# A change to a kernel

A Trainium2 kernel in Tile. Each change is traced through the code before it is run; then its result is given, and at the end why.

## The inputs

From the reference program:

~~~python
D_MODEL = 1024
BATCH = 1
SEQ = 1024
DEPTH = 1
CHUNK = 64
Q_BLOCK = 128
ATT_WIDTH = D_MODEL // 2
N_DIFF_HEADS = 4
DIFF_HEAD_DIM = ATT_WIDTH // (2 * N_DIFF_HEADS)
GMLP_WIDTH = D_MODEL - ATT_WIDTH
N_GMLP_GROUPS = 4
GMLP_GROUP_DIM = GMLP_WIDTH // N_GMLP_GROUPS
GMLP_CHUNK = 128
IN_WIDTH = 3 * ATT_WIDTH + 2 * GMLP_WIDTH
D_FF = 2816
CONV_WIDTH = 3
ROPE_THETA = 10000.0
LN_EPS = 1e-5
DEEPNORM_ALPHA = (2 * DEPTH) ** 0.25
DEEPNORM_BETA = (8 * DEPTH) ** -0.25
kernel_name = "hybrid_diffattn_gmlp_convffn_deepnorm"
_first_inputs = setup_inputs
_narrow_inputs = setup_inputs
~~~

The reference program's inputs, by name, type and shape:

~~~text
x: float32 [1, 1024, 1024]
w_in: float32 [1, 1024, 2560]
lambda_q1: float32 [1, 64]
lambda_k1: float32 [1, 64]
lambda_q2: float32 [1, 64]
lambda_k2: float32 [1, 64]
subln_g: float32 [1, 128]
gmlp_ln_g: float32 [1, 512]
gmlp_ln_b: float32 [1, 512]
w_spatial: float32 [1, 4, 128, 128]
b_spatial: float32 [1, 4, 128]
w_out: float32 [1, 1024, 1024]
ln1_g: float32 [1, 1024]
ln1_b: float32 [1, 1024]
w_gate: float32 [1, 1024, 2816]
w_up: float32 [1, 1024, 2816]
conv_w: float32 [1, 3, 2816]
conv_b: float32 [1, 2816]
w_down: float32 [1, 2816, 1024]
ln2_g: float32 [1, 1024]
ln2_b: float32 [1, 1024]
~~~

## The kernel

This version passes the check below.

~~~python
import math
from contextlib import ExitStack
import concourse.bass as bass
import concourse.tile as tile
from concourse import mybir
from concourse.masks import make_identity
from concourse._compat import with_exitstack
F32 = mybir.dt.float32
F32R = mybir.dt.float32r
BF16 = mybir.dt.bfloat16
AF = mybir.ActivationFunctionType
ALU = mybir.AluOpType
AX = mybir.AxisListType
P = 128
S = 1024
D = 1024
DFF = 2816
NK = D // P
NT = S // P
NF = DFF // P
H = 4
DV = 128
ATT = 512
EPS = 1e-5
ALPHA = 2.0 ** 0.25
LAMBDA_INIT = 0.8 - 0.6 * math.exp(-0.3 * 0)
QSCALE = 0.125
NEG = -1.0e30
G = 2
@with_exitstack
def hybrid_layer_kernel(
    ctx: ExitStack,
    tc: tile.TileContext,
    xT: bass.AP,
    x: bass.AP,
    w_vz: bass.AP,
    w_qk: bass.AP,
    lams: bass.AP,
    subln_g: bass.AP,
    gln_g: bass.AP,
    gln_b: bass.AP,
    w_sT: bass.AP,
    b_sT: bass.AP,
    w_out: bass.AP,
    ln1_g: bass.AP,
    ln1_b: bass.AP,
    w_gate: bass.AP,
    w_up: bass.AP,
    conv_w: bass.AP,
    conv_b: bass.AP,
    w_down: bass.AP,
    ln2_g: bass.AP,
    ln2_b: bass.AP,
    cos_t: bass.AP,
    sin_t: bass.AP,
    out: bass.AP,
):
    nc = tc.nc
    V = nc.vector
    A = nc.scalar
    PE = nc.tensor
    GP = nc.gpsimd
    def release(pool):
        pool.release()
    const = ctx.enter_context(tc.tile_pool(name="const", bufs=1))
    ypool = ctx.enter_context(tc.tile_pool(name="ypool", bufs=8))
    xpool = ctx.enter_context(tc.tile_pool(name="xpool", bufs=20, side="right"))
    ps1p = ctx.enter_context(tc.tile_pool(name="ps1p", bufs=4, space=bass.MemoryType.PSUM))
    ps2p = ctx.enter_context(tc.tile_pool(name="ps2p", bufs=2, space=bass.MemoryType.PSUM))
    uid = [0]
    def nm(s):
        uid[0] += 1
        return f"{s}{uid[0]}"
    def ps1():
        return ps1p.tile([P, 512], F32, tag="ps1", name=nm("ps1_"))
    def ps2():
        return ps2p.tile([P, 2, 512], F32, tag="ps2", name=nm("ps2_"))
    def xslot(shape, name, dt=F32R):
        return xpool.tile(shape, dt, tag="xs", name=nm(name))
    def yslot(shape, name):
        return ypool.tile(shape, F32, tag="ys", name=nm(name))
    def bc_row(ap, n):
        return ap.rearrange("(o n) -> o n", o=1).broadcast_to([P, n])
    def split(hi, lo, src, lo_eng=None):
        A.activation(hi, src, AF.Copy)
        (lo_eng or V).tensor_tensor(lo, src, hi.bitcast(F32), op=ALU.subtract)
    def mm3(po, lhs, rhs, start, stop):
        (lh, ll), (rh, rl) = lhs, rhs
        PE.matmul(po, lhsT=lh, rhs=rh, start=start, stop=False)
        PE.matmul(po, lhsT=lh, rhs=rl, start=False, stop=False)
        PE.matmul(po, lhsT=ll, rhs=rh, start=False, stop=stop)
    ident = const.tile([P, P], F32, name="ident")
    ones = const.tile([P, P], F32, name="ones")
    mhalf = const.tile([P, 16], F32, name="mhalf")
    m_l = const.tile([P, P], BF16, name="m_l")
    m_r = const.tile([P, 64], BF16, name="m_r")
    lam4 = const.tile([P, 4, 64], F32, name="lam4")
    nlam = const.tile([P, 1], F32, name="nlam")
    sg = const.tile([P, 1], F32, name="sg")
    cw = const.tile([P, NF, 3], F32, name="cw")
    cb = const.tile([P, NF], F32, name="cb")
    zp = tc.alloc_tile_pool(name="zp", bufs=1)
    xt = []
    zw = {}
    def load_x(k):
        raw = zp.tile([P, S], F32, tag="xraw", name=nm("xraw"), bufs=3)
        t = (xslot([P, S], "xh"), xslot([P, S], "xl"))
        n = 2 if k == 0 else 1
        for j in range(n):
            c = slice(j * S // n, (j + 1) * S // n)
            A.dma_start(raw[:, c], xT[k * P : (k + 1) * P, c])
            split(t[0][:, c], t[1][:, c], raw[:, c])
        xt.append(t)
    def load_zw(c, k):
        raw = zp.tile([P, 512], F32, tag="zraw", name=nm("zraw"), bufs=3)
        nc.sync.dma_start(raw, w_vz[k * P : (k + 1) * P, c * 512 : (c + 1) * 512])
        t = zp.tile([P, 2, 512], F32R, tag="zw", name=nm("zw"), bufs=12)
        split(t[:, 0], t[:, 1], raw)
        zw[c, k] = (t[:, 0], t[:, 1])
    def xtok(k, t):
        return tuple(a[:, t * P : (t + 1) * P] for a in xt[k])
    for k in range(NK):
        load_zw(1, k)
        load_x(k)
        if k == 0:
            make_identity(nc, ident)
            V.memset(ones, 1.0)
            V.memset(mhalf, -0.5)
            GP.memset(m_l, 0.0)
            GP.memset(m_l[0:1, 0:64], 1.0)
            GP.memset(m_r, 0.0)
            GP.memset(m_r[0:1, :], NEG)
    glg = zp.tile([P, ATT], F32, name="glg")
    glb = zp.tile([P, ATT], F32, name="glb")
    wsr = zp.tile([P, H, P], F32, name="wsr")
    ws = zp.tile([P, 2, H, P], F32R, name="ws")
    bs = zp.tile([P, H], F32, name="bs")
    GP.dma_start(glg, bc_row(gln_g, ATT))
    GP.dma_start(glb, bc_row(gln_b, ATT))
    GP.dma_start(wsr, w_sT)
    GP.dma_start(bs, b_sT)
    GP.dma_start(lam4, lams.rearrange("(o a) b -> o a b", o=1).broadcast_to([P, 4, 64]))
    GP.dma_start(sg, subln_g)
    GP.dma_start(cw, conv_w)
    GP.dma_start(cb, conv_b)
    GP.affine_select(
        wsr, wsr, pattern=[[0, H], [1, P]], compare_op=ALU.is_ge, fill=0.0, base=0, channel_multiplier=-1
    )
    split(ws[:, 0], ws[:, 1], wsr)
    def proj_tok(c, evac):
        pts = [ps1() for _ in range(4)]
        for k in range(NK):
            for t in range(4):
                mm3(pts[t], xtok(k, t), zw[c, k], k == 0, k == NK - 1)
        for t in range(4):
            evac(t, pts[t])
        for t in range(4, NT, 2):
            pt = ps2()
            for j in range(2):
                for k in range(NK):
                    mm3(pt[:, j], xtok(k, t + j), zw[c, k], k == 0, k == NK - 1)
                evac(t + j, pt[:, j])
    ub = [yslot([P, 2, ATT], "ub") for _ in range(4)]
    def evac_u(t, pt):
        A.activation(ub[t // 2][:, t % 2, :], pt, AF.Gelu)
    proj_tok(1, evac_u)
    for k in range(NK):
        load_zw(2, k)
    vg = {}
    def evac_vg(t, pt):
        cs, tt = t // 4, t % 4
        g32 = zp.tile([P, H, P], F32, tag="g32", name=nm("g32"), bufs=3)
        A.activation(g32, pt.rearrange("p (g d) -> p g d", g=H), AF.Gelu)
        st = zp.tile([P, H, 6], F32, tag="st", name=nm("st"), bufs=2)
        mv = zp.tile([P, H, 2], F32, tag="mv", name=nm("mv"), bufs=2)
        rs = zp.tile([P, H], F32, tag="rs", name=nm("rs"), bufs=2)
        for g in range(H):
            V.bn_stats(st[:, g, :], g32[:, g, :])
        for g in range(H):
            V.bn_aggr(mv[:, g, :], st[:, g, :])
        V.tensor_scalar(rs, mv[:, :, 1], EPS, None, op0=ALU.add)
        GP.tensor_tensor(rs, rs, mhalf[:, 0:H], op=ALU.pow)
        for g in range(H):
            V.tensor_scalar(
                g32[:, g, :], g32[:, g, :], mv[:, g, 0:1], rs[:, g : g + 1], op0=ALU.subtract, op1=ALU.mult
            )
        gf = g32.rearrange("p g d -> p (g d)")
        V.tensor_tensor(gf, gf, glg, op=ALU.mult)
        V.tensor_tensor(gf, gf, glb, op=ALU.add)
        if tt == 0:
            for gp in range(2):
                vg[cs, gp] = (xslot([P, 4, 256], "vgh"), xslot([P, 4, 256], "vgl"))
        for gp in range(2):
            hi, lo = vg[cs, gp]
            split(hi[:, tt, :], lo[:, tt, :], gf[:, gp * 256 : (gp + 1) * 256])
        if tt == 3:
            gate(cs)
    def gate(cs):
        for g in range(H):
            pt = ps1()
            po = pt.rearrange("p (c d) -> p c d", c=4)
            rhs = tuple(a[:, :, (g % 2) * P : (g % 2 + 1) * P] for a in vg[cs, g // 2])
            mm3(po, (ws[:, 0, g, :], ws[:, 1, g, :]), rhs, True, True)
            for j in range(2):
                u = ub[cs * 2 + j][:, :, g * P : (g + 1) * P]
                V.scalar_tensor_tensor(
                    u, po[:, 2 * j : 2 * j + 2, :], bs[:, g : g + 1], u, op0=ALU.add, op1=ALU.mult
                )
    proj_tok(2, evac_vg)
    for k in range(NK):
        load_zw(0, k)
    vr = [yslot([P, 2, ATT], "vr") for _ in range(4)]
    def evac_v(t, pt):
        (A.copy if t % 2 else V.tensor_copy)(vr[t // 2][:, t % 2, :], pt)
    proj_tok(0, evac_v)
    release(zp)
    stk = tc.alloc_tile_pool(name="stk", bufs=11, reuse_waits="tile")
    qp = tc.alloc_tile_pool(name="qp", bufs=1, reuse_waits="tile")
    cos_s = qp.tile([P, S], F32, name="cos_s")
    sin_s = qp.tile([P, S], F32, name="sin_s")
    nc.sync.dma_start(cos_s, cos_t)
    nc.sync.dma_start(sin_s, sin_t)
    nstk = [0]
    def stack(name):
        nstk[0] += 1
        if nstk[0] <= 11:
            return stk.tile([P, S], F32R, tag="stk", name=nm(name))
        return xslot([P, S], name)
    stacks = []
    LOW, HIGH = slice(0, 64), slice(64, 128)
    def rope(pt, cols):
        t1 = qp.tile([P, 512], F32, tag="t1", name=nm("t1"), bufs=3)
        t2 = qp.tile([P, 512], F32, tag="t2", name=nm("t2"), bufs=3)
        V.tensor_tensor(t1, pt, cos_s[:, cols], op=ALU.mult)
        for b in range(0, P, 64):
            lo, hi = slice(b, b + 32), slice(b + 32, b + 64)
            V.tensor_tensor(t2[lo], pt[hi], sin_s[hi, cols], op=ALU.mult)
            V.tensor_tensor(t2[hi], pt[lo], sin_s[lo, cols], op=ALU.mult)
        GP.tensor_tensor(t1, t1, t2, op=ALU.add)
        return t1
    def sub(out_, a, b):
        V.tensor_tensor(out_, a, b.bitcast(F32), op=ALU.subtract)
    for h in range(H):
        wt = []
        for e in (h, H + h):
            raw = qp.tile([P, NK, P], F32, tag="qraw", name=nm("qraw"), bufs=2)
            nc.sync.dma_start(raw, w_qk[e])
            w = qp.tile([P, 2, NK, P], F32R, tag="qw", name=nm("qw"), bufs=2)
            split(w[:, 0], w[:, 1], raw)
            wt.append(w)
        q0, q1, k0, k1, kl = (stack(n) for n in ("qs0_", "qs1_", "kh0_", "kh1_", "kl"))
        stacks.append((q0, q1, k0, k1, kl))
        for sel in range(2):
            for half in range(2):
                cols = slice(half * 512, (half + 1) * 512)
                pt = ps1()
                for k in range(NK):
                    w = wt[sel]
                    mm3(pt, (w[:, 0, k], w[:, 1, k]), tuple(a[:, cols] for a in xt[k]), k == 0, k == NK - 1)
                r = rope(pt, cols)
                if sel == 0:
                    A.copy(q0[LOW, cols], r[LOW])
                    A.copy(q1[HIGH, cols], r[HIGH])
                    sub(q0[HIGH, cols], r[LOW], q0[LOW, cols])
                    sub(q1[LOW, cols], r[HIGH], q1[HIGH, cols])
                else:
                    A.copy(k0[LOW, cols], r[LOW])
                    A.copy(k1[HIGH, cols], r[HIGH])
                    A.copy(k0[HIGH, cols], r[LOW])
                    A.copy(k1[LOW, cols], r[HIGH])
                    sub(kl[LOW, cols], r[LOW], k0[LOW, cols])
                    sub(kl[HIGH, cols], r[HIGH], k1[HIGH, cols])
    release(qp)
    ap = tc.alloc_tile_pool(name="ap", bufs=1, reuse_waits="tile")
    lt = ap.tile([P, 64], F32, name="lt")
    ls = ap.tile([P, 2], F32, name="ls")
    for j in range(2):
        V.tensor_tensor(lt, lam4[:, 2 * j, :], lam4[:, 2 * j + 1, :], op=ALU.mult)
        V.tensor_reduce(ls[:, j : j + 1], lt, axis=AX.X, op=ALU.add)
    A.activation(ls, ls, AF.Exp)
    V.tensor_tensor(nlam, ls[:, 1:2], ls[:, 0:1], op=ALU.subtract)
    V.tensor_scalar(nlam, nlam, LAMBDA_INIT, None, op0=ALU.subtract)
    V.tensor_scalar(sg, sg, 1.0 - LAMBDA_INIT, None, op0=ALU.mult)
    oT = {}
    def softmax_block(h, qb, sm):
        q0, q1, k0, k1, kl = stacks[h]
        L = (qb + 1) * P
        nb = 1 if L <= 512 else 2
        n = L // nb
        nn = max(n, 256)
        qc = slice(qb * P, (qb + 1) * P)
        mx = ap.tile([P, 2], F32, tag="mx", name=nm("mx"), bufs=4)
        ps = []
        for j, (qs, kh, rows) in enumerate(((q0, k0, LOW), (q1, k1, HIGH))):
            sc = ps2()
            for b in range(nb):
                kc = slice(b * n, b * n + nn)
                last = b == nb - 1
                PE.matmul(sc[:, b, 0:nn], lhsT=qs[:, qc], rhs=kh[:, kc], start=True, stop=False)
                if last:
                    PE.matmul(sc[:, b, n - 64 : n], lhsT=m_l, rhs=m_r, start=False, stop=False)
                PE.matmul(sc[:, b, 0:nn], lhsT=qs[rows, qc], rhs=kl[rows, kc], start=False, stop=True)
            V.tensor_reduce(mx[:, j : j + 1], sc[:, 0:nb, 0:n], axis=AX.XY, op=ALU.max)
            V.tensor_scalar(mx[:, j : j + 1], mx[:, j : j + 1], -QSCALE, None, op0=ALU.mult)
            p = ap.tile([P, S], F32, tag=f"p{j}", name=nm(f"p{j}_"), bufs=2)
            A.activation(
                p[:, 0:L].rearrange("p (b n) -> p b n", b=nb),
                sc[:, 0:nb, 0:n],
                AF.Exp,
                bias=mx[:, j : j + 1],
                scale=QSCALE,
                accum_out=sm[:, j : j + 1],
            )
            ps.append(p)
        nr = ap.tile([P, 1], F32, tag="nr", name=nm("nr"), bufs=4)
        V.reciprocal(nr, sm[:, 1:2])
        V.tensor_scalar(nr, nr, sm[:, 0:1], nlam[:, 0:1], op0=ALU.mult, op1=ALU.mult)
        a = ps[0]
        V.scalar_tensor_tensor(a[:, 0:L], ps[1][:, 0:L], nr[:, 0:1], ps[0][:, 0:L], op0=ALU.mult, op1=ALU.add)
        return a
    def attend(h, i, a, sm, vh, vl):
        nkt = 2 * i + 2
        po = ps1()
        for kg in range(nkt // 2):
            hi = ap.tile([P, 2, 2, P], F32R, tag="ath", name=nm("ath"), bufs=5)
            lo = ap.tile([P, 2, 2, P], F32R, tag="atl", name=nm("atl"), bufs=5)
            pt = ps1().rearrange("p (k j q) -> p k j q", k=2, j=2)
            full = kg < i
            for kk in range(2):
                kt = 2 * kg + kk
                for j in range(2):
                    if full or j >= kk:
                        PE.transpose(pt[:, kk, j, :], a[j][:, kt * P : (kt + 1) * P], ident)
            if full:
                split(hi, lo, pt)
            else:
                split(hi[:, 0], lo[:, 0], pt[:, 0])
                split(hi[:, 1, 1], lo[:, 1, 1], pt[:, 1, 1])
                GP.memset(hi[:, 1, 0].bitcast(F32), 0.0)
                GP.memset(lo[:, 1, 0].bitcast(F32), 0.0)
            for kk in range(2):
                kt = 2 * kg + kk
                mm3(po[:, 0:256], (vh[:, kt, :], vl[:, kt, :]), (hi[:, kk], lo[:, kk]), kt == 0, kt == nkt - 1)
        o = ap.tile([P, 256], F32, tag="o", name=nm("o"), bufs=2)
        sq = ap.tile([P, 256], F32, tag="sq", name=nm("sq"), bufs=2)
        A.copy(o, po[:, 0:256])
        A.activation(sq, po[:, 0:256], AF.Square)
        pq = ps1()
        for j in range(2):
            PE.matmul(pq[:, j : j + 1], lhsT=sq[:, j * P : (j + 1) * P], rhs=ones[:, 0:1], start=True, stop=True)
        rs = ap.tile([P, 2], F32, tag="rs", name=nm("rs"), bufs=4)
        s0 = sm[:, :, 0]
        V.scalar_tensor_tensor(rs, s0, EPS, s0, op0=ALU.mult, op1=ALU.mult)
        V.scalar_tensor_tensor(rs, pq[:, 0:2], 1.0 / DV, rs, op0=ALU.mult, op1=ALU.add)
        GP.tensor_tensor(rs, rs, mhalf[:, 0:2], op=ALU.pow)
        dg = ap.tile([P, 2, P], F32, tag="dg", name=nm("dg"), bufs=2)
        for j in range(2):
            GP.tensor_scalar(dg[:, j, :], ident, rs[:, j : j + 1], None, op0=ALU.mult)
        pb = ps1()
        PE.matmul(pb[:, 0:256], lhsT=ones, rhs=dg.rearrange("p j q -> p (j q)"), start=True, stop=True)
        V.scalar_tensor_tensor(o, o, sg[:, 0:1], pb[:, 0:256], op0=ALU.mult, op1=ALU.mult)
        half = i // 2
        if i % 2 == 0:
            oT[h, half] = xslot([P, 2, 512], "oT")
        t = oT[h, half]
        c = slice((i % 2) * 256, (i % 2 + 1) * 256)
        split(t[:, 0, c], t[:, 1, c], o, lo_eng=GP)
    pend = None
    for h in range(H):
        vh, vl = xslot([P, NT, DV], "vh"), xslot([P, NT, DV], "vl")
        for j in range(4):
            split(
                vh[:, 2 * j : 2 * j + 2, :], vl[:, 2 * j : 2 * j + 2, :], vr[j][:, :, h * DV : (h + 1) * DV], lo_eng=GP
            )
        for i in range(4):
            sm = ap.tile([P, 2, 2], F32, tag="sm", name=nm("sm"), bufs=4)
            a = [softmax_block(h, 2 * i + j, sm[:, j, :]) for j in range(2)]
            if pend is not None:
                attend(*pend)
            pend = (h, i, a, sm, vh, vl)
    attend(*pend)
    release(ap)
    release(stk)
    op = tc.alloc_tile_pool(name="op", bufs=1, reuse_waits="tile")
    obT = {}
    for half in range(2):
        for g in range(H):
            t = op.tile([P, 2, 512], F32R, tag="obT", name=nm("obT"), bufs=8)
            pt = ps1()
            for c in range(4):
                cc = half * 4 + c
                PE.transpose(pt[:, c * P : (c + 1) * P], ub[cc // 2][:, cc % 2, g * P : (g + 1) * P], ident)
            split(t[:, 0], t[:, 1], pt)
            obT[g, half] = t
    def load_row(pool, ap_, name):
        t = pool.tile([P, D], F32, name=name)
        GP.dma_start(t, bc_row(ap_, D))
        return t
    g1 = load_row(op, ln1_g, "g1")
    b1 = load_row(op, ln1_b, "b1")
    x1 = []
    stats = []
    x1T = {}
    def lnorm(pool, r, st, o, g, b):
        mv = pool.tile([P, 2], F32, tag="mv", name=nm("mv"), bufs=3)
        V.bn_aggr(mv, st)
        rs = pool.tile([P, 1], F32, tag="rs", name=nm("rs"), bufs=3)
        V.tensor_scalar(rs, mv[:, 1:2], EPS, None, op0=ALU.add)
        GP.tensor_tensor(rs, rs, mhalf[:, 0:1], op=ALU.pow)
        for c in (slice(0, 512), slice(512, 1024)):
            V.tensor_scalar(o[:, c], r[:, c], mv[:, 0:1], rs[:, 0:1], op0=ALU.subtract, op1=ALU.mult)
            V.tensor_tensor(o[:, c], o[:, c], g[:, c], op=ALU.mult)
            V.tensor_tensor(o[:, c], o[:, c], b[:, c], op=ALU.add)
    for c in range(2):
        cols = slice(c * 512, (c + 1) * 512)
        wo = {}
        for e in (4, 5, 6, 7, 0, 1, 2, 3):
            raw = op.tile([P, 512], F32, tag="oraw", name=nm("oraw"), bufs=3)
            nc.sync.dma_start(raw, w_out[e * P : (e + 1) * P, cols])
            w = op.tile([P, 2, 512], F32R, tag="ow", name=nm("ow"), bufs=8)
            split(w[:, 0], w[:, 1], raw)
            wo[e] = (w[:, 0], w[:, 1])
        for t in range(NT):
            xn = op.tile([P, 512], F32, tag="xn", name=nm("xn"), bufs=3)
            A.dma_start(xn, x[t * P : (t + 1) * P, cols])
            pt = ps1()
            tk = slice((t % 4) * P, (t % 4 + 1) * P)
            for n, e in enumerate((4, 5, 6, 7, 0, 1, 2, 3)):
                src = oT[e, t // 4] if e < 4 else obT[e - 4, t // 4]
                mm3(pt, (src[:, 0, tk], src[:, 1, tk]), wo[e], n == 0, n == 7)
            if c == 0:
                x1.append(yslot([P, D], "x1"))
                stats.append(op.tile([P, 2, 6], F32, tag="stt", name=nm("stt"), bufs=8))
            V.scalar_tensor_tensor(x1[t][:, cols], xn, ALPHA, pt, op0=ALU.mult, op1=ALU.add)
            V.bn_stats(stats[t][:, c, :], x1[t][:, cols])
            if c == 0:
                continue
            lnorm(op, x1[t], stats[t], x1[t], g1, b1)
            half = t // 4
            if t % 4 == 0:
                for ep in range(4):
                    x1T[half, ep] = (xslot([P, 2, 512], "x1h"), xslot([P, 2, 512], "x1l"))
            for eg in range(2):
                pt = ps1().rearrange("p (e q) -> p e q", e=4)
                for e in range(4):
                    PE.transpose(pt[:, e, :], x1[t][:, (eg * 4 + e) * P : (eg * 4 + e + 1) * P], ident)
                for k in range(2):
                    hi, lo = x1T[half, eg * 2 + k]
                    split(hi[:, :, tk], lo[:, :, tk], pt[:, 2 * k : 2 * k + 2, :])
    release(op)
    fp = tc.alloc_tile_pool(name="fp", bufs=1, reuse_waits="tile")
    g2 = load_row(fp, ln2_g, "g2")
    b2 = load_row(fp, ln2_b, "b2")
    def load_gu(w, f):
        raw = fp.tile([P, NK, P], F32, tag="raw", name=nm("raw"), bufs=3)
        nc.sync.dma_start(raw, w[f])
        t = fp.tile([P, 2, NK, P], F32R, tag="gu", name=nm("gu"), bufs=3)
        split(t[:, 0], t[:, 1], raw)
        return t
    def up_gate(f):
        res = []
        for w in (w_gate, w_up):
            wt = load_gu(w, f)
            pt = ps2()
            for half in range(2):
                for k in range(NK):
                    rhs = tuple(a[:, k % 2, :] for a in x1T[half, k // 2])
                    mm3(pt[:, half], (wt[:, 0, k], wt[:, 1, k]), rhs, k == 0, k == NK - 1)
            res.append(pt.rearrange("p a b -> p (a b)"))
        pg, pu = res
        c = fp.tile([P, S], F32, tag="c", name=nm("c"), bufs=3)
        A.activation(c, pg, AF.Identity, scale=cw[:, f, 2:3], bias=cb[:, f : f + 1])
        V.scalar_tensor_tensor(c[:, 1:S], pg[:, 0 : S - 1], cw[:, f, 1:2], c[:, 1:S], op0=ALU.mult, op1=ALU.add)
        V.scalar_tensor_tensor(c[:, 2:S], pg[:, 0 : S - 2], cw[:, f, 0:1], c[:, 2:S], op0=ALU.mult, op1=ALU.add)
        A.activation(c, c, AF.Silu)
        V.tensor_tensor(c, c, pu, op=ALU.mult)
        yh, yl = xslot([P, S], "yh"), xslot([P, S], "yl")
        split(yh, yl, c)
        raw = fp.tile([P, D], F32, tag="raw", name=nm("raw"), bufs=3)
        nc.sync.dma_start(raw, w_down[f * P : (f + 1) * P, :])
        wd = fp.tile([P, 2, D], F32R, tag="wd", name=nm("wd"), bufs=3)
        split(wd[:, 0], wd[:, 1], raw)
        return (yh, yl), wd
    def down(first, grp, last):
        for t in range(NT):
            tk = slice(t * P, (t + 1) * P)
            st = None
            if last:
                st = fp.tile([P, 2, 6], F32, tag="st", name=nm("st"), bufs=3)
            for c in range(2):
                cols = slice(c * 512, (c + 1) * 512)
                pt = ps1()
                for n, ((yh, yl), wd) in enumerate(grp):
                    mm3(pt, (yh[:, tk], yl[:, tk]), (wd[:, 0, cols], wd[:, 1, cols]), n == 0, n == len(grp) - 1)
                acc = x1[t][:, cols]
                if first:
                    V.scalar_tensor_tensor(acc, acc, ALPHA, pt, op0=ALU.mult, op1=ALU.add)
                else:
                    V.tensor_tensor(acc, acc, pt, op=ALU.add)
                if last:
                    V.bn_stats(st[:, c, :], acc)
            if last:
                o = fp.tile([P, D], F32, tag="o", name=nm("o"), bufs=1)
                lnorm(fp, x1[t], st, o, g2, b2)
                nc.sync.dma_start(out[tk, :], o)
    pend = None
    cur = []
    for f in range(NF):
        cur.append(up_gate(f))
        if pend is not None:
            down(*pend)
            pend = None
        if len(cur) == G or f == NF - 1:
            pend = (f < G, cur, f == NF - 1)
            cur = []
    down(*pend)
    release(fp)
def kernel(**inputs):
    import numpy as np
    import concourse.bacc as _bacc
    from concourse.bass_utils import run_bass_kernel_spmd as _run
    def lay(a):
        return np.ascontiguousarray(a)
    v = {n: np.asarray(a) for n, a in inputs.items()}
    x = v["x"][0]
    w_in = v["w_in"][0]
    def tiles(w, n):
        return lay(w.reshape(NK, P, n, P).transpose(2, 1, 0, 3))
    half = 32
    e = np.arange(0, 64, 2, dtype=np.float32) / np.float32(64)
    inv = np.float32(1.0) / np.power(10000.0, e.astype(np.float64)).astype(np.float32)
    ang = (np.arange(S, dtype=np.float32)[None, :] * inv[:, None]).astype(np.float64)
    cos = np.cos(ang).astype(np.float32)
    sin = np.sin(ang).astype(np.float32)
    arrays = {
        "xT": lay(x.T),
        "x": lay(x),
        "w_vz": lay(w_in[:, 1024:]),
        "w_qk": tiles(w_in[:, :1024], 8),
        "lams": lay(np.concatenate([v["lambda_q1"], v["lambda_k1"], v["lambda_q2"], v["lambda_k2"]], axis=0)),
        "subln_g": lay(v["subln_g"][0].reshape(P, 1)),
        "gln_g": lay(v["gmlp_ln_g"][0]),
        "gln_b": lay(v["gmlp_ln_b"][0]),
        "w_sT": lay(v["w_spatial"][0].transpose(2, 0, 1)),
        "b_sT": lay(v["b_spatial"][0].T),
        "w_out": lay(v["w_out"][0]),
        "ln1_g": lay(v["ln1_g"][0]),
        "ln1_b": lay(v["ln1_b"][0]),
        "w_gate": tiles(v["w_gate"][0], NF),
        "w_up": tiles(v["w_up"][0], NF),
        "conv_w": lay(v["conv_w"][0].reshape(3, NF, P).transpose(2, 1, 0)),
        "conv_b": lay(v["conv_b"][0].reshape(NF, P).T),
        "w_down": lay(v["w_down"][0]),
        "ln2_g": lay(v["ln2_g"][0]),
        "ln2_b": lay(v["ln2_b"][0]),
        "cos_t": lay(np.concatenate([cos] * 4, axis=0)),
        "sin_t": lay(np.concatenate([sin, -sin] * 2, axis=0)),
    }
    nc = _bacc.Bacc("TRN2", target_bir_lowering=False, num_devices=1)
    args = [nc.dram_tensor(n, a.shape, F32, kind="ExternalInput").ap() for n, a in arrays.items()]
    args.append(nc.dram_tensor("out", (S, D), F32, kind="ExternalOutput").ap())
    with tile.TileContext(nc) as tc:
        hybrid_layer_kernel(tc, *args)
    r = _run(nc, [arrays], core_ids=[0])
    return np.asarray(r.results[0]["out"]).reshape(1, S, D)
~~~

## The check

Each version is built for the chip and then run in the instruction-level simulator with its race detector on. The run must end, and the outputs must be finite and agree with the reference within bounds. A version can fail by a data race, a semaphore race, a deadlock, NaN or inf, wrong values, a read of memory that it has not written, or a refusal by the build. The simulator fills memory that was never written with NaN and refuses most reads of bytes that still belong to an earlier tile. Tile gives a tile its slot at its first write; tiles of one tag take their slots in the order in which the code first writes them, while other ready work may be reordered; a deadlock over slots is found when the kernel is built.

## Change 1, to the kernel above

~~~diff
--- before.py
+++ after.py
@@ -27,6 +27,7 @@
 QSCALE = 0.125
 NEG = -1.0e30
 G = 2
+EV = ("AA", "AA")
 @with_exitstack
 def hybrid_layer_kernel(
     ctx: ExitStack,
@@ -65,16 +66,24 @@
     const = ctx.enter_context(tc.tile_pool(name="const", bufs=1))
     ypool = ctx.enter_context(tc.tile_pool(name="ypool", bufs=8))
     xpool = ctx.enter_context(tc.tile_pool(name="xpool", bufs=20, side="right"))
-    ps1p = ctx.enter_context(tc.tile_pool(name="ps1p", bufs=4, space=bass.MemoryType.PSUM))
-    ps2p = ctx.enter_context(tc.tile_pool(name="ps2p", bufs=2, space=bass.MemoryType.PSUM))
     uid = [0]
     def nm(s):
         uid[0] += 1
         return f"{s}{uid[0]}"
+    psum = []
+    def open_psum(n1, n2):
+        for p in reversed(psum):
+            p.release()
+        psum[:] = [
+            tc.alloc_tile_pool(
+                name=nm(f"psum{w}_"), bufs=b, space=bass.MemoryType.PSUM, reuse_waits="tile" if psum else "pool"
+            )
+            for w, b in ((1, n1), (2, n2))
+        ]
     def ps1():
-        return ps1p.tile([P, 512], F32, tag="ps1", name=nm("ps1_"))
+        return psum[0].tile([P, 512], F32, tag="ps1", name=nm("ps1_"))
     def ps2():
-        return ps2p.tile([P, 2, 512], F32, tag="ps2", name=nm("ps2_"))
+        return psum[1].tile([P, 2, 512], F32, tag="ps2", name=nm("ps2_"))
     def xslot(shape, name, dt=F32R):
         return xpool.tile(shape, dt, tag="xs", name=nm(name))
     def yslot(shape, name):
@@ -89,6 +98,7 @@
         PE.matmul(po, lhsT=lh, rhs=rh, start=start, stop=False)
         PE.matmul(po, lhsT=lh, rhs=rl, start=False, stop=False)
         PE.matmul(po, lhsT=ll, rhs=rh, start=False, stop=stop)
+    open_psum(4, 2)
     ident = const.tile([P, P], F32, name="ident")
     ones = const.tile([P, P], F32, name="ones")
     mhalf = const.tile([P, 16], F32, name="mhalf")
@@ -147,25 +157,26 @@
         wsr, wsr, pattern=[[0, H], [1, P]], compare_op=ALU.is_ge, fill=0.0, base=0, channel_multiplier=-1
     )
     split(ws[:, 0], ws[:, 1], wsr)
-    def proj_tok(c, evac):
-        pts = [ps1() for _ in range(4)]
-        for k in range(NK):
+    def proj_tok(c, evac, mid=None, nxt=None):
+        for base in (0, 4):
+            if base == 0:
+                pts = [ps1() for _ in range(4)]
+            else:
+                pp = [ps2() for _ in range(2)]
+                pts = [p[:, j] for p in pp for j in range(2)]
+            for k in range(NK):
+                if base and nxt is not None:
+                    load_zw(nxt, k)
+                for t in range(4):
+                    mm3(pts[t], xtok(k, base + t), zw[c, k], k == 0, k == NK - 1)
+            if base == 0 and mid is not None:
+                mid()
             for t in range(4):
-                mm3(pts[t], xtok(k, t), zw[c, k], k == 0, k == NK - 1)
-        for t in range(4):
-            evac(t, pts[t])
-        for t in range(4, NT, 2):
-            pt = ps2()
-            for j in range(2):
-                for k in range(NK):
-                    mm3(pt[:, j], xtok(k, t + j), zw[c, k], k == 0, k == NK - 1)
-                evac(t + j, pt[:, j])
+                evac(base + t, pts[t])
     ub = [yslot([P, 2, ATT], "ub") for _ in range(4)]
     def evac_u(t, pt):
         A.activation(ub[t // 2][:, t % 2, :], pt, AF.Gelu)
-    proj_tok(1, evac_u)
-    for k in range(NK):
-        load_zw(2, k)
+    proj_tok(1, evac_u, nxt=2)
     vg = {}
     def evac_vg(t, pt):
         cs, tt = t // 4, t % 4
@@ -193,8 +204,6 @@
         for gp in range(2):
             hi, lo = vg[cs, gp]
             split(hi[:, tt, :], lo[:, tt, :], gf[:, gp * 256 : (gp + 1) * 256])
-        if tt == 3:
-            gate(cs)
     def gate(cs):
         for g in range(H):
             pt = ps1()
@@ -206,13 +215,12 @@
                 V.scalar_tensor_tensor(
                     u, po[:, 2 * j : 2 * j + 2, :], bs[:, g : g + 1], u, op0=ALU.add, op1=ALU.mult
                 )
-    proj_tok(2, evac_vg)
-    for k in range(NK):
-        load_zw(0, k)
+    proj_tok(2, evac_vg, nxt=0)
+    gate(0)
     vr = [yslot([P, 2, ATT], "vr") for _ in range(4)]
     def evac_v(t, pt):
         (A.copy if t % 2 else V.tensor_copy)(vr[t // 2][:, t % 2, :], pt)
-    proj_tok(0, evac_v)
+    proj_tok(0, evac_v, mid=lambda: gate(1))
     release(zp)
     stk = tc.alloc_tile_pool(name="stk", bufs=11, reuse_waits="tile")
     qp = tc.alloc_tile_pool(name="qp", bufs=1, reuse_waits="tile")
@@ -238,8 +246,8 @@
             V.tensor_tensor(t2[hi], pt[lo], sin_s[lo, cols], op=ALU.mult)
         GP.tensor_tensor(t1, t1, t2, op=ALU.add)
         return t1
-    def sub(out_, a, b):
-        V.tensor_tensor(out_, a, b.bitcast(F32), op=ALU.subtract)
+    def sub(out_, a, b, scale=1.0):
+        V.scalar_tensor_tensor(out_, a, scale, b.bitcast(F32), op0=ALU.mult, op1=ALU.subtract)
     for h in range(H):
         wt = []
         for e in (h, H + h):
@@ -259,10 +267,10 @@
                     mm3(pt, (w[:, 0, k], w[:, 1, k]), tuple(a[:, cols] for a in xt[k]), k == 0, k == NK - 1)
                 r = rope(pt, cols)
                 if sel == 0:
-                    A.copy(q0[LOW, cols], r[LOW])
-                    A.copy(q1[HIGH, cols], r[HIGH])
-                    sub(q0[HIGH, cols], r[LOW], q0[LOW, cols])
-                    sub(q1[LOW, cols], r[HIGH], q1[HIGH, cols])
+                    A.activation(q0[LOW, cols], r[LOW], AF.Copy, scale=QSCALE)
+                    A.activation(q1[HIGH, cols], r[HIGH], AF.Copy, scale=QSCALE)
+                    sub(q0[HIGH, cols], r[LOW], q0[LOW, cols], QSCALE)
+                    sub(q1[LOW, cols], r[HIGH], q1[HIGH, cols], QSCALE)
                 else:
                     A.copy(k0[LOW, cols], r[LOW])
                     A.copy(k1[HIGH, cols], r[HIGH])
@@ -272,6 +280,7 @@
                     sub(kl[HIGH, cols], r[HIGH], k1[HIGH, cols])
     release(qp)
     ap = tc.alloc_tile_pool(name="ap", bufs=1, reuse_waits="tile")
+    open_psum(2, 3)
     lt = ap.tile([P, 64], F32, name="lt")
     ls = ap.tile([P, 2], F32, name="ls")
     for j in range(2):
@@ -282,82 +291,141 @@
     V.tensor_scalar(nlam, nlam, LAMBDA_INIT, None, op0=ALU.subtract)
     V.tensor_scalar(sg, sg, 1.0 - LAMBDA_INIT, None, op0=ALU.mult)
     oT = {}
-    def softmax_block(h, qb, sm):
-        q0, q1, k0, k1, kl = stacks[h]
+    blocks = [(h, qb) for h in range(H) for qb in range(NT)]
+    NB = len(blocks)
+    st_pair = {}
+    st_sc, st_mx, st_p, st_a, st_sm, st_tr, st_at, st_o = {}, {}, {}, {}, {}, {}, {}, {}
+    def dims(qb):
         L = (qb + 1) * P
         nb = 1 if L <= 512 else 2
-        n = L // nb
-        nn = max(n, 256)
+        return L, nb, L // nb
+    def scores(n, j):
+        h, qb = blocks[n]
+        q0, q1, k0, k1, kl = stacks[h]
+        qs, kh, rows = ((q0, k0, LOW), (q1, k1, HIGH))[j]
+        L, nb, w = dims(qb)
+        ww = max(w, 256)
         qc = slice(qb * P, (qb + 1) * P)
-        mx = ap.tile([P, 2], F32, tag="mx", name=nm("mx"), bufs=4)
-        ps = []
-        for j, (qs, kh, rows) in enumerate(((q0, k0, LOW), (q1, k1, HIGH))):
+        if nb == 2:
             sc = ps2()
-            for b in range(nb):
-                kc = slice(b * n, b * n + nn)
-                last = b == nb - 1
-                PE.matmul(sc[:, b, 0:nn], lhsT=qs[:, qc], rhs=kh[:, kc], start=True, stop=False)
-                if last:
-                    PE.matmul(sc[:, b, n - 64 : n], lhsT=m_l, rhs=m_r, start=False, stop=False)
-                PE.matmul(sc[:, b, 0:nn], lhsT=qs[rows, qc], rhs=kl[rows, kc], start=False, stop=True)
-            V.tensor_reduce(mx[:, j : j + 1], sc[:, 0:nb, 0:n], axis=AX.XY, op=ALU.max)
-            V.tensor_scalar(mx[:, j : j + 1], mx[:, j : j + 1], -QSCALE, None, op0=ALU.mult)
-            p = ap.tile([P, S], F32, tag=f"p{j}", name=nm(f"p{j}_"), bufs=2)
-            A.activation(
-                p[:, 0:L].rearrange("p (b n) -> p b n", b=nb),
-                sc[:, 0:nb, 0:n],
-                AF.Exp,
-                bias=mx[:, j : j + 1],
-                scale=QSCALE,
-                accum_out=sm[:, j : j + 1],
-            )
-            ps.append(p)
+        elif j == 0:
+            sc = st_pair[n] = ps2()
+        else:
+            sc = st_pair[n]
+        st_sc[n, j] = sc[:, j : j + 1, 0:w] if nb == 1 else sc[:, :, 0:w]
+        for b in range(nb):
+            kc = slice(b * w, b * w + ww)
+            o = sc[:, j if nb == 1 else b, :]
+            PE.matmul(o[:, 0:ww], lhsT=qs[:, qc], rhs=kh[:, kc], start=True, stop=False)
+            if b == nb - 1:
+                PE.matmul(o[:, w - 64 : w], lhsT=m_l, rhs=m_r, start=False, stop=False)
+            PE.matmul(o[:, 0:ww], lhsT=qs[rows, qc], rhs=kl[rows, kc], start=False, stop=True)
+    def rowmax(n, j):
+        h, qb = blocks[n]
+        L, nb, w = dims(qb)
+        if j == 0:
+            st_mx[n] = ap.tile([P, 2], F32, tag="mx", name=nm("mx"), bufs=4)
+        mx = st_mx[n]
+        if nb == 2:
+            V.tensor_reduce(mx[:, j : j + 1], st_sc[n, j], axis=AX.XY, op=ALU.max, negate=True)
+        elif j == 1:
+            V.tensor_reduce(mx, st_pair[n][:, :, 0:w], axis=AX.X, op=ALU.max, negate=True)
+    def expo(n, j):
+        h, qb = blocks[n]
+        L, nb, w = dims(qb)
+        sc = st_sc.pop((n, j))
+        if j == 0 and qb % 2 == 0:
+            st_sm[h, qb // 2] = ap.tile([P, 2, 2], F32, tag="sm", name=nm("sm"), bufs=5)
+        sm = st_sm[h, qb // 2][:, qb % 2, :]
+        p = xslot([P, S], "p0_", F32) if j == 0 else ap.tile([P, S], F32, tag="p1", name=nm("p1_"), bufs=3)
+        A.activation(
+            p[:, 0:L].rearrange("p (b n) -> p b n", b=nb),
+            sc,
+            AF.Exp,
+            bias=st_mx[n][:, j : j + 1],
+            accum_out=sm[:, j : j + 1],
+        )
+        st_p[n, j] = p
+    def combine(n):
+        h, qb = blocks[n]
+        L, nb, w = dims(qb)
+        sm = st_sm[h, qb // 2][:, qb % 2, :]
+        p0, p1 = st_p.pop((n, 0)), st_p.pop((n, 1))
         nr = ap.tile([P, 1], F32, tag="nr", name=nm("nr"), bufs=4)
         V.reciprocal(nr, sm[:, 1:2])
-        V.tensor_scalar(nr, nr, sm[:, 0:1], nlam[:, 0:1], op0=ALU.mult, op1=ALU.mult)
-        a = ps[0]
-        V.scalar_tensor_tensor(a[:, 0:L], ps[1][:, 0:L], nr[:, 0:1], ps[0][:, 0:L], op0=ALU.mult, op1=ALU.add)
-        return a
-    def attend(h, i, a, sm, vh, vl):
+        V.scalar_tensor_tensor(nr, sm[:, 0:1], nlam[:, 0:1], nr, op0=ALU.mult, op1=ALU.mult)
+        V.scalar_tensor_tensor(p0[:, 0:L], p1[:, 0:L], nr[:, 0:1], p0[:, 0:L], op0=ALU.mult, op1=ALU.add)
+        st_a[n] = p0
+    def at_tiles(h, i):
+        if (h, i) not in st_at:
+            st_at[h, i] = [ap.tile([P, 4, 2, P], F32, tag="at", name=nm("at"), bufs=4) for _ in range((2 * i + 5) // 4)]
+            GP.memset(st_at[h, i][-1][:, (2 * i + 1) % 4, 0], 0.0)
+        return st_at[h, i]
+    def transp(n, part):
+        h, qb = blocks[n]
+        i, j = qb // 2, qb % 2
+        m = min(4, qb + 1 - part * 4)
+        if m <= 0:
+            return
+        pt = ps1().rearrange("p (k q) -> p k q", k=4)
+        for k in range(m):
+            kt = part * 4 + k
+            PE.transpose(pt[:, k, :], st_a[n][:, kt * P : (kt + 1) * P], ident)
+        st_tr[n, part] = (pt, m)
+    def evac(n, part):
+        if (n, part) not in st_tr:
+            return
+        h, qb = blocks[n]
+        pt, m = st_tr.pop((n, part))
+        t = at_tiles(h, qb // 2)[part]
+        (A.copy if EV[n % 2][part] == "A" else V.tensor_copy)(t[:, 0:m, qb % 2, :], pt[:, 0:m, :])
+    def attend(h, i):
         nkt = 2 * i + 2
         po = ps1()
-        for kg in range(nkt // 2):
-            hi = ap.tile([P, 2, 2, P], F32R, tag="ath", name=nm("ath"), bufs=5)
-            lo = ap.tile([P, 2, 2, P], F32R, tag="atl", name=nm("atl"), bufs=5)
-            pt = ps1().rearrange("p (k j q) -> p k j q", k=2, j=2)
-            full = kg < i
-            for kk in range(2):
-                kt = 2 * kg + kk
-                for j in range(2):
-                    if full or j >= kk:
-                        PE.transpose(pt[:, kk, j, :], a[j][:, kt * P : (kt + 1) * P], ident)
-            if full:
-                split(hi, lo, pt)
-            else:
-                split(hi[:, 0], lo[:, 0], pt[:, 0])
-                split(hi[:, 1, 1], lo[:, 1, 1], pt[:, 1, 1])
-                GP.memset(hi[:, 1, 0].bitcast(F32), 0.0)
-                GP.memset(lo[:, 1, 0].bitcast(F32), 0.0)
-            for kk in range(2):
-                kt = 2 * kg + kk
-                mm3(po[:, 0:256], (vh[:, kt, :], vl[:, kt, :]), (hi[:, kk], lo[:, kk]), kt == 0, kt == nkt - 1)
-        o = ap.tile([P, 256], F32, tag="o", name=nm("o"), bufs=2)
-        sq = ap.tile([P, 256], F32, tag="sq", name=nm("sq"), bufs=2)
+        at = st_at.pop((h, i))
+        for kt in range(nkt):
+            PE.matmul(
+                po[:, 0:256],
+                lhsT=vr[kt // 2][:, kt % 2, h * DV : (h + 1) * DV],
+                rhs=at[kt // 4][:, kt % 4],
+                start=kt == 0,
+                stop=kt == nkt - 1,
+            )
+        st_o[h, i] = po
+    def norm_o(h, i):
+        po = st_o[h, i]
+        o = ap.tile([P, 256], F32, tag="o", name=nm("o"), bufs=3)
+        sq = ap.tile([P, 256], F32, tag="sq", name=nm("sq"), bufs=1)
         A.copy(o, po[:, 0:256])
         A.activation(sq, po[:, 0:256], AF.Square)
+        st_o[h, i] = (o, sq)
+    def norm_ssq(h, i):
+        o, sq = st_o[h, i]
         pq = ps1()
         for j in range(2):
             PE.matmul(pq[:, j : j + 1], lhsT=sq[:, j * P : (j + 1) * P], rhs=ones[:, 0:1], start=True, stop=True)
+        st_o[h, i] = (o, pq)
+    def norm_rs(h, i):
+        o, pq = st_o[h, i]
         rs = ap.tile([P, 2], F32, tag="rs", name=nm("rs"), bufs=4)
-        s0 = sm[:, :, 0]
+        s0 = st_sm.pop((h, i))[:, :, 0]
         V.scalar_tensor_tensor(rs, s0, EPS, s0, op0=ALU.mult, op1=ALU.mult)
         V.scalar_tensor_tensor(rs, pq[:, 0:2], 1.0 / DV, rs, op0=ALU.mult, op1=ALU.add)
         GP.tensor_tensor(rs, rs, mhalf[:, 0:2], op=ALU.pow)
+        st_o[h, i] = (o, rs)
+    def norm_dg(h, i):
+        o, rs = st_o[h, i]
         dg = ap.tile([P, 2, P], F32, tag="dg", name=nm("dg"), bufs=2)
         for j in range(2):
-            GP.tensor_scalar(dg[:, j, :], ident, rs[:, j : j + 1], None, op0=ALU.mult)
+            V.tensor_scalar(dg[:, j, :], ident, rs[:, j : j + 1], None, op0=ALU.mult)
+        st_o[h, i] = (o, dg)
+    def norm_pb(h, i):
+        o, dg = st_o[h, i]
         pb = ps1()
         PE.matmul(pb[:, 0:256], lhsT=ones, rhs=dg.rearrange("p j q -> p (j q)"), start=True, stop=True)
+        st_o[h, i] = (o, pb)
+    def norm_end(h, i):
+        o, pb = st_o.pop((h, i))
         V.scalar_tensor_tensor(o, o, sg[:, 0:1], pb[:, 0:256], op0=ALU.mult, op1=ALU.mult)
         half = i // 2
         if i % 2 == 0:
@@ -365,21 +433,44 @@
         t = oT[h, half]
         c = slice((i % 2) * 256, (i % 2 + 1) * 256)
         split(t[:, 0, c], t[:, 1, c], o, lo_eng=GP)
-    pend = None
-    for h in range(H):
-        vh, vl = xslot([P, NT, DV], "vh"), xslot([P, NT, DV], "vl")
-        for j in range(4):
-            split(
-                vh[:, 2 * j : 2 * j + 2, :], vl[:, 2 * j : 2 * j + 2, :], vr[j][:, :, h * DV : (h + 1) * DV], lo_eng=GP
-            )
-        for i in range(4):
-            sm = ap.tile([P, 2, 2], F32, tag="sm", name=nm("sm"), bufs=4)
-            a = [softmax_block(h, 2 * i + j, sm[:, j, :]) for j in range(2)]
-            if pend is not None:
-                attend(*pend)
-            pend = (h, i, a, sm, vh, vl)
-    attend(*pend)
+    def at_blk(f, n, *a):
+        if 0 <= n < NB:
+            f(n, *a)
+    def at_pair(f, n):
+        if 0 <= n < NB and n % 2 == 1:
+            f(blocks[n][0], blocks[n][1] // 2)
+    with tc.manual_schedule():
+        for n in range(NB + 8):
+            small = 0 <= n < NB and blocks[n][1] < 4
+            at_blk(scores, n, 0)
+            if small:
+                at_blk(scores, n, 1)
+            at_blk(transp, n - 2, 0)
+            at_blk(transp, n - 2, 1)
+            at_pair(norm_rs, n - 5)
+            at_pair(norm_end, n - 7)
+            at_pair(norm_dg, n - 6)
+            at_blk(rowmax, n, 0)
+            if small:
+                at_blk(rowmax, n, 1)
+            at_blk(expo, n, 0)
+            if small:
+                at_blk(expo, n, 1)
+            at_blk(evac, n - 2, 0)
+            if not small:
+                at_blk(scores, n, 1)
+            at_blk(combine, n - 1)
+            if not small:
+                at_blk(rowmax, n, 1)
+            at_blk(evac, n - 2, 1)
+            if not small:
+                at_blk(expo, n, 1)
+            at_pair(attend, n - 3)
+            at_pair(norm_o, n - 3)
+            at_pair(norm_ssq, n - 4)
+            at_pair(norm_pb, n - 6)
     release(ap)
+    open_psum(4, 2)
     release(stk)
     op = tc.alloc_tile_pool(name="op", bufs=1, reuse_waits="tile")
     obT = {}
@@ -411,6 +502,19 @@
             V.tensor_scalar(o[:, c], r[:, c], mv[:, 0:1], rs[:, 0:1], op0=ALU.subtract, op1=ALU.mult)
             V.tensor_tensor(o[:, c], o[:, c], g[:, c], op=ALU.mult)
             V.tensor_tensor(o[:, c], o[:, c], b[:, c], op=ALU.add)
+    def x1_transp(t):
+        half = t // 4
+        tk = slice((t % 4) * P, (t % 4 + 1) * P)
+        if t % 4 == 0:
+            for ep in range(4):
+                x1T[half, ep] = (xslot([P, 2, 512], "x1h"), xslot([P, 2, 512], "x1l"))
+        for eg in range(2):
+            pt = ps1().rearrange("p (e q) -> p e q", e=4)
+            for e in range(4):
+                PE.transpose(pt[:, e, :], x1[t][:, (eg * 4 + e) * P : (eg * 4 + e + 1) * P], ident)
+            for k in range(2):
+                hi, lo = x1T[half, eg * 2 + k]
+                split(hi[:, :, tk], lo[:, :, tk], pt[:, 2 * k : 2 * k + 2, :])
     for c in range(2):
         cols = slice(c * 512, (c + 1) * 512)
         wo = {}
@@ -422,7 +526,7 @@
             wo[e] = (w[:, 0], w[:, 1])
         for t in range(NT):
             xn = op.tile([P, 512], F32, tag="xn", name=nm("xn"), bufs=3)
-            A.dma_start(xn, x[t * P : (t + 1) * P, cols])
+            nc.sync.dma_start(xn, x[t * P : (t + 1) * P, cols])
             pt = ps1()
             tk = slice((t % 4) * P, (t % 4 + 1) * P)
             for n, e in enumerate((4, 5, 6, 7, 0, 1, 2, 3)):
@@ -436,17 +540,10 @@
             if c == 0:
                 continue
             lnorm(op, x1[t], stats[t], x1[t], g1, b1)
-            half = t // 4
-            if t % 4 == 0:
-                for ep in range(4):
-                    x1T[half, ep] = (xslot([P, 2, 512], "x1h"), xslot([P, 2, 512], "x1l"))
-            for eg in range(2):
-                pt = ps1().rearrange("p (e q) -> p e q", e=4)
-                for e in range(4):
-                    PE.transpose(pt[:, e, :], x1[t][:, (eg * 4 + e) * P : (eg * 4 + e + 1) * P], ident)
-                for k in range(2):
-                    hi, lo = x1T[half, eg * 2 + k]
-                    split(hi[:, :, tk], lo[:, :, tk], pt[:, 2 * k : 2 * k + 2, :])
+            if t >= 2:
+                x1_transp(t - 2)
+    x1_transp(NT - 2)
+    x1_transp(NT - 1)
     release(op)
     fp = tc.alloc_tile_pool(name="fp", bufs=1, reuse_waits="tile")
     g2 = load_row(fp, ln2_g, "g2")
@@ -510,11 +607,13 @@
         if pend is not None:
             down(*pend)
             pend = None
-        if len(cur) == G or f == NF - 1:
+        if f == NF - 1 or (len(cur) == G and f != NF - 2):
             pend = (f < G, cur, f == NF - 1)
             cur = []
     down(*pend)
     release(fp)
+    for p in reversed(psum):
+        p.release()
 def kernel(**inputs):
     import numpy as np
     import concourse.bacc as _bacc
~~~

### Trace

1. Hunks in order.
 - `EV = ("AA", "AA")` is a constant that picks the evacuation engine.
 - `open_psum` replaces two fixed PSUM pools. It is called with (4,2), (2,3), (4,2), which is 4+4, 2+6 and 4+4 banks.
 - `proj_tok` gains `mid` and `nxt`: tokens 4..7 now use two `ps2` tiles with k outermost, and `load_zw(nxt, k)` moves inside.
 - `gate(0)` moves after `proj_tok(2)`; `gate(1)` runs as `mid` of `proj_tok(0)`.
 - Queries carry `QSCALE`, and `sub` becomes `scalar_tensor_tensor`.
 - Attention becomes a software pipeline under `tc.manual_schedule()`. Tags are `mx` 4, `sm` 5, `p1` 3, `at` 4, `o` 3, `sq` 1, `dg` 2; `p0` comes from tag `xs`; `vr` is read directly.
 - `x1_transp` is delayed two tokens, `xn` loads move to sync, the `down` grouping condition changes, and the PSUM pools are released at the end.

2. `open_psum`. `nm` is defined above it, and the first call precedes any `ps1()`. All three layouts total 8 banks. Release is in reverse order of allocation. The later pools pass `reuse_waits="tile"`, as the SBUF pools `stk`, `qp`, `ap`, `op` and `fp` do, so each new tile waits only on the old accessors of its own banks.

3. `zw` with 12 slots. `zw[1,0..7]` take 8, and `load_zw(2,0..3)` take the other 4. `load_zw(2,4)` needs `zw[1,0]`, whose last reader is the base=4, k=0 group, already written before k=4. Likewise (2,7) needs `zw[1,3]`. This closes.

4. Accumulation in the new `proj_tok`. Each `pts[t]` is one bank, either a `ps1` tile or `p[:, j]` of 512 fp32. Interleaving t inside k therefore never opens two groups in one bank, which is the case the Trainium skill's PSUM page warns of.

5. Does `vg[1,*]` block on slots freed later in the text? `xs` has 20: `xt` 16 plus `vg[0]` 4. The `vg[1]` splits at t=4 need `gate(0)` to finish reading `vg[0]`, and `gate(0)` is written later. `gate(0)` needs `ws`, `bs`, `ub`, `vg[0]` and `ps1` slots that are free after t=0..3 were evacuated; none needs `vg[1]`. Ready work may be reordered, so there is no cycle.

6. Does `mid` deadlock? In `proj_tok(0)` four `pts` hold all `ps1` slots, and `gate(1)` asks for a fifth before `evac(base + t, ...)`. The evacuations write `vr`, whose `ys` slots are free (4 `ub` + 4 `vr` = 8), and depend only on completed groups. They are ready and can go ahead of the gate matmul. The first-write order of `ps1` is respected. No cycle.

7. Query scaling. The high part is round(r/8), and the low part is `r*QSCALE - hi`, exact up to the same rounding because 1/8 is a power of two. The exponential now has scale 1. `negate=True` makes `mx` equal to minus the maximum, which is the required bias. The mask adds -1e30, so the exponential gives 0.

8. Score shapes. For qb=0, w=128 and ww=256, keys 0..255, and only 0:w is read. For qb=4, L=640, w=320, blocks 0..319 and 320..639. For qb=7, w=512. Small blocks put j in bank j of one `ps2`, and `tensor_reduce(mx, [:, :, 0:w], axis=X)` gives [P,2]. `rowmax(n,0)` only makes the tile there, and `rowmax(n,1)` precedes both `expo` calls.

9. `xs` in attention. Stacks 12..20 hold 9, leaving 11. `p0(n)` lives from `expo(n)` to `transp` at n+2, about 3 slots. `oT` grows to 8. By the end of head 2 at most 6 `oT` exist, so 5 remain; head 2's four stacks then free. This suffices.

10. `at`. Counts (2i+5)//4 are 1,1,2,2, matching 2,4,6,8 key tiles. For i=1, qb=2 writes k=0..2 with j=0, the memset fills k=3 with j=0, and qb=3 writes k=0..3 with j=1; every byte `attend` reads is written. For i=3 the last tile's index is 7%4=3 and qb=6 part 1 has m=3. Tiles made at iteration e+2 are consumed at e+4, where the next pair is made first: 2+2=4 slots. The preceding pair was consumed at e+2, earlier on PE.

11. `ps1` with 2 slots under a fixed order is the serious suspicion. An odd iteration ends with `norm_ssq` (pq) and `norm_pb` (pb), both live. The next even one writes `transp` parts 0 and 1 before `norm_rs` and `norm_end`, which free them. The wait is PE on Vector. Vector's `norm_rs` needs pq and `sm`; `norm_end` needs `o` and pb. All were produced by earlier PE and Scalar work, and Vector's earlier operations need only scores already issued on PE. No cycle arises when order is held per engine.
 - In the odd iteration, pq and pb wait for `evac` on Scalar, behind `expo(n,0)`, behind `rowmax(n,0)`, behind `scores(n,0)`, which comes first on PE.
 - In an even iteration po waits for `evac(n-2,0)` similarly. The next `transp` may wait for `norm_o`, behind `expo(n,1)`, behind `scores(n,1)`, earlier on PE.
 - If the manual schedule demanded one global order instead of one per engine, this would stop the build; the printed lines do not state which.

12. `ps2` with 3 slots. `scores(n+1,1)` reuses a slot freed by `expo(n,0)`, whose inputs are earlier on PE and Vector. Closed.

13. Other lifetimes. `o` is made at n, n+2, n+4, and `norm_end` for the first runs at n+4 before the new `norm_o`; 3 suffice. `sq` is read at n+1 before its remake at n+2. `sm` is made at e and popped at e+6 before that iteration's `expo`: at most 3 live of 5. `p1` dies at n+1. The final pair, block 31, ends at iteration 38; the loop reaches 39.

14. Order of data. For block b: `combine` at b+1, `transp`/`evac` at b+2, `attend` at b+3, ssq b+4, rs b+5, dg/pb b+6, end b+7. Within b+6, `norm_dg` precedes `norm_pb`. Each read follows its writer.

15. Operands. `attend` uses fp32 on both sides; `dg` moves to Vector, SBUF only; GpSimd touches no PSUM. Per-partition bytes in `ap` fall: old p, ath/atl, o, sq, dg about 42 KiB; new 12+16+3+1+2 = 34 KiB.

16. Tail. `x1` needs all 8 `ys` slots; `ub` is free after the obT transposes and `vr` after `attend`. `x1T` needs 16 `xs`; `oT[*,0]` frees four after t=3 and the half-1 tiles come later: 4+16=20. `x1_transp` for 6 and 7 precedes `release(op)`. With NF=22 groups still close at odd f, and f=20 has `len(cur)` 1, so the grouping is unchanged.

17. Weighing. No wrong index, unwritten byte or slot cycle appears. The riskiest access is `transp` taking a `ps1` slot still held by pq or pb; it closes because `V.scalar_tensor_tensor(rs, pq[:, 0:2], ...)` and the read of `pb[:, 0:256]` depend only on earlier PE work. The residual risk is the manual scheduler's rule. The forecast is a pass.

Verdict before the run: it passes the check (chance of passing: 82 in 100).

### Result

The version passed the check.

## Why change 1 passed

A near version deadlocked:

~~~text
DeadlockException: Deadlock detected!
Tile ps1_352_2258 (needed by I-2259, InstMatmult from kernel.py::373) is waiting for a slot of tag 'ps1' of pool 'psum1_233' (bufs=2); all of that tag's slots are held by ps1_349_2247, ps1_350_2250.
If the tiles on a line above must be live at the same time, raise bufs= for their tag or give some of them another tag.
  line 661, in kernel: with tile.TileContext(nc) as tc:
~~~

From that version to this one:

~~~diff
--- before.py
+++ after.py
@@ -448,4 +448,6 @@
             at_blk(transp, n - 2, 0)
             at_blk(transp, n - 2, 1)
+            at_pair(norm_rs, n - 5)
+            at_pair(norm_end, n - 7)
             at_pair(norm_dg, n - 6)
             at_blk(rowmax, n, 0)
@@ -464,6 +466,4 @@
             if not small:
                 at_blk(expo, n, 1)
-            at_pair(norm_rs, n - 5)
-            at_pair(norm_end, n - 7)
             at_pair(attend, n - 3)
             at_pair(norm_o, n - 3)
~~~

The weak point is `open_psum(2, 3)`: tag `ps1` has two slots. An odd iteration ends with `norm_ssq` and `norm_pb`, whose `pq` and `pb` fill both. The next even iteration's `transp` needs a slot, freed only by Vector's reads in `norm_rs` and `norm_end`.

Here those reads precede `at_blk(rowmax, n, 0)`, so on Vector they depend only on work that PE issued before `transp`.

In the near version they followed `at_blk(rowmax, n, 1)`. For blocks that are not `small`, that waits for `scores(n, 1)`, which follows `transp` on PE. PE waits for Vector and Vector for PE: a cycle.

The message says `ps1_352` waits while `ps1_349` and `ps1_350` hold both slots. It does not name their roles, but the numbers likely fit `pq` (two matmuls), `pb` (one), a `ps2` tile with five score matmuls, then the first transpose, I-2259. Five matmuls means `nb == 2`, hence not `small`.

The deciding rule, that under `tc.manual_schedule()` each engine keeps the written order while slots are finite, is inferred from the code and this message. The build stopped, so nothing reached a chip.

The trace in hindsight. Step 11 decided it: it saw `pq` and `pb` holding both `ps1` slots at the even iteration's `transp` and closed this by Vector's earlier work needing "only scores already issued on PE". That is exactly what the near version breaks. It did not state that the position of `norm_rs` before `rowmax` is what makes this true. Its open doubt, whether the manual schedule demands one global order, rested on builder behaviour not printed; the pass settles it, since `transp` is written before `norm_rs` yet the build found no deadlock. Step 6's early evacuations rested on reordering of ready work, and the build agrees. The recounts hold: 42 against 34 KiB in `ap`, four `at` slots, last end at iteration 38 of 39.

To carry over. When a hand-ordered software pipeline shares a small PSUM tag, check for each new tile that the reads freeing its slot stand, on their own engine, before any instruction that needs later work of the engine that is waiting.
